# A change to a kernel

A Trainium2 kernel in raw Bass. Each change is traced through the code before it is run; then its result is given, and at the end why.

## The inputs

From the reference program:

~~~python
D_MODEL = 1024
BATCH = 1
SEQ = 512
DEPTH = 2
CTX_LEN = 256
GRID_W = 64
N_MIXERS = 4
MLP_HIDDEN = 4 * D_MODEL
N_MOD = 6
NORM_EPS = 1e-6
NEG_INF = -1e30
ATTN_HEADS = 16
ATTN_KV_HEADS = 4
ATTN_GROUP = ATTN_HEADS // ATTN_KV_HEADS
HEAD_DIM = D_MODEL // ATTN_HEADS
WINDOW = 128
ATTN_BLOCK = 128
ROPE_BASE = 10000.0
ROPE_AXIS_DIM = HEAD_DIM // 2
ROPE_FREQS = ROPE_AXIS_DIM // 2
GLA_HEADS = 4
GLA_KEY_DIM = D_MODEL // 2
GLA_VAL_DIM = D_MODEL
GLA_DK = GLA_KEY_DIM // GLA_HEADS
GLA_DV = GLA_VAL_DIM // GLA_HEADS
GLA_GATE_RANK = 16
GLA_TAU = 16.0
SCAN_CHUNK = 64
RWKV_HEAD_SIZE = 64
RWKV_HEADS = D_MODEL // RWKV_HEAD_SIZE
RWKV_DECAY_RANK = 64
RWKV_AAA_RANK = 64
RWKV_GATE_RANK = 128
RWKV_LN_EPS = 64e-5
L2_EPS = 1e-12
HGRN_EXPAND = 128
HGRN_HEADS = D_MODEL // HGRN_EXPAND
HGRN_FORGET_DIM = HGRN_HEADS * HGRN_EXPAND
HGRN_IN_DIM = D_MODEL // HGRN_HEADS
N_ATTN_LAYERS = (DEPTH + 3) // N_MIXERS
N_GLA_LAYERS = (DEPTH + 2) // N_MIXERS
DEPTH_2 = 1
CHUNK = 64
def setup_inputs(seed=0):
    out = dict(first_inputs(seed))
    for name, value in second_inputs(seed + 1).items():
        if name != "x":
            out[name + "_2"] = value
    return out
def setup_inputs(seed=0):
    import zlib
    import numpy as np
    out = dict(_drawn_inputs(seed))
    spreads = {}
    factors = {'g_post_mix': 3.098,
     'g_pre_mlp': 3.933,
     'g_post_mlp': 3.417,
     'attn_sink': 8.0,
     'gla_g_norm': 5.267,
     'mix_norm_gain_2': 5.508,
     'b_gate_2': 8.0,
     'q_gain_2': 8.0,
     'k_gain_2': 8.0,
     'rel_bias_2': 7.785,
     'ssm_lambda_re_2': 188.592,
     'ssm_lambda_im_2': 10.226,
     'ssm_log_step_2': 3.302,
     'ssm_b_re_2': 23.326,
     'ssm_b_im_2': 21.641,
     'ssm_c_re_2': 23.464,
     'ssm_c_im_2': 23.508,
     'b_glu_2': 36.629,
     'group_bias_2': 64.0,
     'expert_bias_2': 64.0,
     'ffn_norm_gain_2': 8.0}
    for name, (base, spread) in spreads.items():
        noise = np.random.default_rng([zlib.crc32(name.encode()), seed]).standard_normal(out[name].shape)
        drawn = base * np.exp(spread * noise) if base else spread * noise
        out[name] = jnp.asarray(drawn.astype(out[name].dtype))
    for name, factor in factors.items():
        out[name] = (out[name] * factor).astype(out[name].dtype)
    return out
~~~

## The kernel

This version passes the check below. Parts that the changes do not touch are left out, as marked.

~~~python
from contextlib import ExitStack
import concourse.bass as bass
import numpy as np
from concourse import mybir
F32 = mybir.dt.float32
FR = mybir.dt.float32r
I32 = mybir.dt.int32
ALU = mybir.AluOpType
ACT = mybir.ActivationFunctionType
AX = mybir.AxisListType
P = 128
D = 1024
# ... lines 13 to 43 left out
def schedule():
# ... lines 45 to 47 left out
    def dense(name, col, which=0, row=0):
        tiles.append((True, name, which, row, col))
# ... lines 50 to 52 left out
    for t in (8, 9, 0, 1, 2, 3, 4, 5, 6, 7, 10, 11):
        dense("attn_w_qkv", t * P)
        for _ in range(rides_after(t)):
            mod(0, next(rides))
    dense("attn_w_o", 0)
    for t in range(KT):
        if t < KT - 1:
            dense("attn_w_o", (t + 1) * P)
        for _ in range(3 if t < 4 else 2):
            mod(0, next(rides))
    for i in range(MLP_STEPS):
        for t in range(16):
            if t < 8:
                dense("w_mlp_in", (8 * i + t) * P)
            else:
                dense("w_mlp_out", (t - 8) * P, row=i * D)
            if t < 12:
                mod(1, 12 * i + t)
    for h in range(-1, GLA_HEADS):
        if h + 1 < GLA_HEADS:
            dense("gla_w_in", 512 + (h + 1) * P)
            dense("gla_w_in", (h + 1) * P)
        if h >= 0:
            for v in range(2):
                dense("gla_w_in", 2 * D + h * GLA_DV + v * P)
        if h + 1 < GLA_HEADS:
            for v in range(2):
                dense("gla_w_in", D + (h + 1) * GLA_DV + v * P)
    for t in range(KT):
        dense("gla_w_o", t * P)
    for i in range(MLP_STEPS):
        for t in range(KT):
            dense("w_mlp_in", (8 * i + t) * P, 1)
        for t in range(KT):
            dense("w_mlp_out", t * P, 1, i * D)
    for t in range(4):
        dense("w_in_2", 1536 + t * P)
    for half in range(2):
        for t in (2 * half, 2 * half + 1):
            dense("w_in_2", t * P)
            dense("w_in_2", 512 + t * P)
        for t in (2 * half, 2 * half + 1):
            dense("w_in_2", 1024 + t * P)
    for t in range(16):
        dense("w_in_2", 2048 + t * P)
    for t in range(2):
        dense("w_glu_2", 2 * t * P)
    for t in range(KT):
        dense("w_branch_2", t * P)
    for t in range(KT):
        dense("w_out_2", t * P)
    for g in range(EXPERT_GROUPS):
        for e in range(EXPERTS_PER):
            for name in ("w_e_gate_2", "w_e_up_2"):
                for t in range(2):
                    dense(name, t * P, EXPERTS_PER * g + e)
        for t in range(KT):
            dense("w_e_down_2", t * P, 0, g * D)
    return tiles
class At:
    def __init__(self, kinds):
        self.kinds = kinds
        self.u = self.d = self.n = 0
        self.it = None
        self.per = (0, 0, 0)
    def enter(self, it, u, d, n):
        self.it, self.per = it, (u, d, n)
    def leave(self, trips):
        self.u += (trips - 1) * self.per[0]
        self.d += (trips - 1) * self.per[1]
        self.n += (trips - 1) * self.per[2]
        self.it, self.per = None, (0, 0, 0)
    def next_dense(self):
        self.u += 1
        self.d += 1
        self.to_dense()
    def to_dense(self):
        while self.u < len(self.kinds) and not self.kinds[self.u]:
            self.u += 1
    def _times(self, static, per, mod):
        if self.it is None or per == 0:
            return static
        assert per % mod == 0
        return self.it * (per // mod) + static
    def tile(self, add=1):
        return self._times(self.u // RING + add, self.per[0], RING)
    def landed(self):
        if self.it is None:
            return 16 * (self.u // RING + 1)
        return self.it * (16 * (self.per[0] // RING)) + 16 * (self.u // RING + 1)
    def dense(self, add):
        return self._times(self.d + add, self.per[1], 1)
    def group(self, add=1):
        return self._times(self.n + add, self.per[2], 1)
    def bank_uses(self):
        return self._times(self.n // BANKS, self.per[2], BANKS)
def parts_of(tokens):
    return [(0, LAT, 0), (LAT, T, 1)] if tokens == T else [(0, LAT, 0)]
def cuts_of(tokens):
    return [(0, 384), (384, 768)] if tokens == T else [(0, 512)]
# ... lines 153 to 158 stand in the diff
    QUADS = []
    for c in range(CELLS):
        QUADS += [(c, 0), (c, 1)] + [(c - 1, 4), (c - 1, 5)] * (c > 0) + [(c, 2), (c, 3)]
    QUADS += [(CELLS - 1, 4), (CELLS - 1, 5)]
    with ctx:
        sem_cache = {}
        def sem(name):
            if name not in sem_cache:
                sem_cache[name] = ctx.enter_context(nc.semaphore(name))
            return sem_cache[name]
        def sb(stack, name, shape, dt=F32):
            return stack.enter_context(nc.sbuf_tensor(name, shape, dt))
        X = sb(ctx, "X", [P, KT, T])
        with ExitStack() as s0:
            PT = sb(s0, "PT", [P, PT_RING, 512])
            QB = sb(s0, "QB", [P, 2, 4, P], FR)
            SPREAD = sb(s0, "SPREAD", [P, 4, P])
            RC = sb(s0, "RC", [P, 2, 2, P])
            RCT = sb(s0, "RCT", [64, 512])
            RCS = sb(s0, "RCS", [64, 16])
            OU = sb(s0, "OU", [P, 2, 2, P])
        with ExitStack() as s7:
            PAIRS = sb(s7, "PAIRS", [P, KT, T])
        with ExitStack() as s9:
            G = sb(s9, "G", [P, 2, CELLS, KT, P], FR)
            HTOK = sb(s9, "HTOK", [P, 2, LAT // P, D], FR)
            HT = sb(s9, "HT", [P, 2, KT, P], FR)
        with ExitStack() as s10:
            GPLACE = sb(s10, "GPLACE", [P, 2, CELLS, KT, P])
            MW1 = sb(s10, "MW1", [P, 2, 4, TILE], FR)
        HH = sb(ctx, "HH", [P, KT, T], FR)
        HL = sb(ctx, "HL", [P, KT, T], FR)
        with ExitStack() as s8:
            A2F = sb(s8, "A2F", [P, 2, KT, T])
        A2 = sb(ctx, "A2", [P, 2, KT, T], FR)
        AH, AL = A2[:, 0, :, :], A2[:, 1, :, :]
        with ExitStack() as s11:
            MRAW = sb(s11, "MRAW", [P, ERING, TILE])
        RAW = sb(ctx, "RAW", [P, RING, TILE])
        WH = sb(ctx, "WH", [P, WRING, TILE], FR)
        WL = sb(ctx, "WL", [P, WRING, TILE], FR)
        TQ = sb(ctx, "TQ", [P, 2, T])
        TR = sb(ctx, "TR", [P, T])
        VECS = sb(ctx, "VECS", [P, NVEC])
        ROWS = sb(ctx, "ROWS", [P, NROW])
        CONST = sb(ctx, "CONST", [P, 4 * P])
        MOD = sb(ctx, "MOD", [P, 96, 2])
        MODT = sb(ctx, "MODT", [P, 20, 2])
        AMP = sb(ctx, "AMP", [P, 4, KT, 2])
        GATE = sb(ctx, "GATE", [P, 4, KT, 2])
        EPSV = sb(ctx, "EPSV", [P, 1])
        QUARTER = sb(ctx, "QUARTER", [P, 1])
        SSMP = sb(ctx, "SSMP", [P, 13, 16])
        NIL = sb(ctx, "NIL", [P, 1])
        IDENT, ONES, SWAP, HALVES = (CONST[:, i * P:(i + 1) * P] for i in range(4))
        def s6_small():
            return (3 * KT * 20 + 14 * 16 + 64 + 8 + 8 + P + 16 + 16 + 24 + 32 + 8 + 8 + 8 + 32 + 32)
        def vec(name, i=0, n=1):
            at = VEC[name][0] + i
            return VECS[:, at:at + n]
        with ExitStack() as s1:
            KDH = sb(s1, "KDH", [P, KV_HEADS, T], FR)
            KDL = sb(s1, "KDL", [P, KV_HEADS, T], FR)
            VF = sb(s1, "VF", [P, T // P, KV_HEADS, 2 * HD])
            COND = sb(s1, "COND", [P, 2, D])
            MPROD = sb(s1, "MPROD", [P, D])
            COS = sb(s1, "COS", [P, LAT])
            SIN = sb(s1, "SIN", [P, LAT])
            BAND = sb(s1, "BAND", [P, 3 * P])
            BANDF = sb(s1, "BANDF", [P, 2, P], FR)
            IDF = sb(s1, "IDF", [P, P], FR)
            TOP = sb(s1, "TOP", [P, 2, GROUP])
            SHIFT = sb(s1, "SHIFT", [P, 2, GROUP], FR)
            SINKS = sb(s1, "SINKS", [P, GROUP, GROUP])
            PICK = sb(s1, "PICK", [P, P], FR)
            DELTA = sb(s1, "DELTA", [P, 2, GROUP, GROUP])
            NEGSINK = sb(s1, "NEGSINK", [P, KV_HEADS, GROUP])
            SINKD = sb(s1, "SINKD", [P, KV_HEADS, GROUP, GROUP])
            COLS = sb(s1, "COLS", [P, 2])
        with ExitStack() as s3:
# ... lines 239 to 248 left out
            S = sb(s3, "S", [P, 4, GLA_DV])
# ... lines 250 to 393 left out
        hi_done = sem("weight_high")
# ... lines 395 to 425 left out
        def split_high(act, at, nxt):
# ... lines 427 to 432 left out
            nxt.next_dense()
# ... lines 434 to 437 left out
        def split_low(dve, nxt):
            if nxt.u >= NRING:
                return
            w = nxt.d % WRING
            dve.wait_ge(hi_done, nxt.dense(1))
            dve.tensor_tensor(WL[:, w, :], RAW[:, nxt.u % RING, :], WH[:, w, :].bitcast(F32), ALU.subtract
                              ).then_inc(raw_done[nxt.u % RING], 1)
            nxt.next_dense()
# ... lines 446 to 471 left out
        def feature_tiles_by_k(pe, at, xh, xl, cuts, ready, tiles=1, also=None):
            todo = []
            for t in range(tiles):
                at.to_dense()
# ... lines 476 to 508 left out
        def keep_clock(pe, n, out):
            for _ in range(n):
# ... lines 511 to 626 left out
        def after(name, per=1, base=0):
            return lambda e, k: e.wait_ge(sem(name), base + per * (k + 1))
        def Xk(tokens):
            return lambda k: X[:, k, 0:tokens]
        def Yk(tokens):
            return lambda k: Y[:, k, 0:tokens]
        def blocks():
            out, first = [], 0
            for g in range(KV_HEADS):
                for b in (0, 1, 4, 2, 3, 5):
                    near = [kb for kb in (b - 1, b, b + 1) if 0 <= kb < LAT // P] if b < LAT // P else []
                    keys = near + [4, 5]
                    out.append((len(out), g, b, near, keys, first))
                    first += len(keys)
            return out
        WORK = blocks()
        def values_through(n):
            return WORK[n][5] + len(WORK[n][4])
        def queries(g, b):
            return A2[:, :, 2 * g:2 * g + 2, b * P:(b + 1) * P]
        def rope_splits(r):
            return 2 * (r + 1)
        block = ctx.enter_context(nc.Block())
        @block.sync
        def _(sp):
            sp.dma_start(COND[:, :, :], a["cond"]).then_inc(sem("cond_landed"), 16)
            sp.dma_start(VECS[:, :], a["vec"]).then_inc(loads, 16)
            sp.dma_start(CONST[:, :], a["const"]).then_inc(loads, 16)
            sp.dma_start(ROWS[:, :], a["row"]).then_inc(loads, 16)
            for i in range(RING):
                sp.dma_start(RAW[:, i, :], a["stream"][i]).then_inc(raw_full[i], 16)
            for k in range(KT):
                sp.dma_start(X[:, k, :], a["x"][:, k, :]).then_inc(sem(f"x_landed{k // 4}"), 16)
            sp.dma_start(COS[:, :], a["rope"][:, 0:LAT]).then_inc(rope_loads, 16)
            sp.dma_start(SIN[:, :], a["rope"][:, LAT:2 * LAT]).then_inc(rope_loads, 16)
            sp.dma_start(BAND[:, :], a["rope"][:, 2 * LAT:]).then_inc(rope_loads, 16)
            rounds = NRING // RING
            with sp.Fori(1, rounds) as r:
                for i in range(RING):
                    sp.wait_ge(raw_done[i], r)
                    sp.dma_start(RAW[:, i, :], a["stream"][bass.ds(r * RING + i, 1)].rearrange("o p n -> (o p) n")
                                 ).then_inc(raw_full[i], 16)
            for t in range(RING * rounds, NRING):
                sp.wait_ge(raw_done[t % RING], t // RING)
                sp.dma_start(RAW[:, t % RING, :], a["stream"][t]).then_inc(raw_full[t % RING], 16)
            sp.wait_ge(sem("route"), ROUTE_CELLS)
            group_of = [sp.value_load(GROUP_OF[0:1, c:c + 1], min_val=0, max_val=EXPERT_GROUPS - 1) for c in range(CELLS)]
            for i in range(RING):
                sp.wait_ge(raw_done[i], RING_USES[i])
            for i, (c, kind) in enumerate(QUADS):
                for t in range(4):
                    j = 4 * i + t
                    if j == RING:
                        sp.wait_ge(mm_done, DENSE_GROUPS)
                    if j >= ERING:
                        sp.wait_ge(sem("expert_taken"), j - ERING + 1)
                    tile = a["stream"][bass.ds(group_of[c] * GROUP_TILES + (NRING + 4 * kind + t), 1)]
                    sp.dma_start(MRAW[:, j % ERING, :], tile.rearrange("o p n -> (o p) n")).then_inc(expert_landed[j % ERING], 16)
            for k in range(KT):
                sp.wait_ge(sem("quad_read"), len(QUADS) + k + 1)
                sp.dma_start(out_d[:, k, :], X[:, k, 0:LAT]).then_inc(sem("stored"), 16)
            sp.wait_ge(sem("stored"), 16 * KT)
        @block.gpsimd
        def _(pool):
            pool.memset(EPSV[:, :], EPS).then_inc(sem("eps_set"), 1)
            pool.memset(QUARTER[:, :], TWO_PI / 4.0).then_inc(sem("eps_set"), 1)
            pool.memset(VF[:, :, :, HD:2 * HD], 1.0).then_inc(sem("eps_set"), 1)
            norm_wait(pool, "post0", "x", KT)
            for k in range(KT):
                pool.memset(Y[:, k, :], 0.0).then_inc(sem("y_zero"), 1)
            norm_wait(pool, "post2", "x", KT)
            for k in range(KT):
                pool.memset(Y[:, k, 0:LAT], 0.0).then_inc(sem("y_zero"), 1)
            pool.wait_ge(sem("ssm_prep"), SSM_PREP)
            def outputs_scaled(i):
                pool.wait_ge(sem(f"ssm_mats{i % 2}"), 16 * (i // 2 + 1))
                if i:
                    pool.wait_ge(sem("ssm_out"), i)
                for c, f in ((0, 11), (1, 5)):
                    pool.tensor_scalar(TQ[:, 0:2, LAT + c * P:LAT + (c + 1) * P], MATS[:, i % 2, 2:4, :],
                                       PV(f)[:, i:i + 1], None, ALU.mult).then_inc(sem("c_steps"), 1)
                pool.wait_ge(sem("c_steps"), 2 * i + 2)
                pool.tensor_tensor(CM(0), CM(0), CM(3), ALU.add).then_inc(sem("ssm_c"), 1)
# ... lines 710 to 717 stand in the diff
                pool.tensor_scalar(SELT[:, c, :], DROW, SLOT[:, c:c + 1], None, ALU.is_equal).then_inc(sem("slots_picked"), 1)
        @block.tensor
        def _(pe):
            at = At(kinds)
            c768, c512 = cuts_of(T), cuts_of(LAT)
            pe.wait_ge(loads, 16 * NLOADS)
            for k in range(KT):
                norm_sum(pe, "pre0", T, k)
            at.u = 16
            def rotate(r, back):
                if r >= 2:
                    pe.wait_ge(sem("rope_sine"), 2 * (r - 2) + 1)
                wait_read(pe, at, back)
                wait_read(pe, at, back - 1)
                pe.matmul(XP[:, r % 2, :], SWAP, TQ[:, r % 2, 0:LAT], start=True, stop=True).then_inc(sem("rope_swapped"), 1)
            feature_tiles_by_k(pe, at, HH, HL, c768, norm_ready("pre0", T), 2)
            rotate(0, 4)
            for r in range(2, 10):
                at.to_dense()
                feature_tile(pe, at, HH, HL, c768)
                rotate(r - 1, 4)
            rotate(9, 2)
            at.to_dense()
            token_tiles(pe, at, T // P, 2)
            def row_scores(n, g, b, near, c):
                i, (e, j) = 4 * n + c, divmod(c, 2)
                p = i % 2
                if i >= 2:
                    pe.wait_ge(sem("row_max"), i - 1)
                if c == 0 and n:
                    pe.wait_ge(sem("rows_low"), n)
                q = A2[:, e, 2 * g + j, b * P:(b + 1) * P]
                if near:
                    w = P * len(near)
                    pe.matmul(DP[:, 2 * p, 512 - w:512], q, KDH[:, g, near[0] * P:(near[-1] + 1) * P], start=True, stop=False)
                    if b > 0:
                        pe.matmul(DP[:, 2 * p, 512 - w:512 - w + P], IDF[:, :], BANDF[:, 0, :], start=False,
                                  stop=(b == LAT // P - 1))
                    if b < LAT // P - 1:
                        pe.matmul(DP[:, 2 * p, 512 - P:512], IDF[:, :], BANDF[:, 1, :], start=False, stop=True)
                pe.matmul(DP[:, 2 * p + 1, 0:CTX], q, KDH[:, g, LAT:T], start=True, stop=True).then_inc(sem("scored"), 1)
            def turn_rows(n):
                pe.wait_ge(sem("sink_term"), n + 1)
                for c in range(GROUP):
                    last = pe.transpose(DP[:, 1 + c // 2 * 2, 256 + c % 2 * P:384 + c % 2 * P], SPREAD[:, c, :], IDENT)
                last.then_inc(sem("rows_turned"), 1)
            def key_scores(n, g, b, near, kt, s):
                if s >= 2:
                    pe.wait_ge(sem("exponentials"), s - 1)
                out = XP[:, s % 2, :].rearrange("p (e j n) -> p e j n", e=2, j=2)
                keys = slice(kt * P, (kt + 1) * P)
                pe.matmul(out, KDH[:, g, keys], queries(g, b), start=True, stop=False)
                edge = (kt - b) if kt < LAT // P and b < LAT // P else 0
                rows = XP[:, s % 2, :].rearrange("p (c n) -> p c n", c=4)
                last = pe.matmul(rows, KDL[:, g, keys], QB[:, n % 2, :, :], start=False, stop=(edge == 0))
                if edge:
                    last = pe.matmul(rows, BANDF[:, 0 if edge < 0 else 1, :], IDF[:, :].unsqueeze(1).to_broadcast((P, 4, P)),
                                     start=False, stop=True)
                last.then_inc(sem("keyed"), 1)
            def weighted_values(n, g, kt, s, stop):
                pe.wait_ge(sem("exponentials"), s + 1)
                pe.matmul(XP[:, 2 + n % 2, :], VF[:, kt, g, :], PT[:, s % PT_RING, :], start=False, stop=stop).then_inc(sem("attended"), 1)
            for b in range(BANKS):
                wait_read(pe, at, b + 1)
            pe.wait_ge(sem("rope_low"), rope_splits(9))
            pe.wait_ge(sem("band_ready"), 2 + KV_HEADS)
            pe.wait_ge(sem("sink_steps"), 9)
            for n in range(2):
                for c in range(GROUP):
                    row_scores(n, *WORK[n][1:4], c)
                if n == 0:
                    turn_rows(0)
            pe.wait_ge(sem("eps_set"), 3)
            for n, g, b, near, keys, first in WORK:
                pe.wait_ge(sem("rows_low"), n + 1)
                pe.wait_ge(sem("queries_copied"), 2 * n + 2)
                for i, kt in enumerate(keys):
                    key_scores(n, g, b, near, kt, first + i)
                if n + 1 < len(WORK):
                    turn_rows(n + 1)
# ... lines 798 to 806 left out
            for t in range(KT):
                at.to_dense()
# ... lines 809 to 812 left out
            for it in range(MLP_STEPS):
                for t in range(2 * KT):
                    at.to_dense()
# ... lines 816 to 1195 left out
        def _(act):
            at, nxt = At(kinds), At(kinds)
            nxt.to_dense()
# ... lines 1199 to 1738 left out
        def _(dve):
            at, nxt = At(kinds), At(kinds)
            nxt.to_dense()
# ... lines 1742 to 1781 left out
            split_low(dve, nxt)
            split_low(dve, nxt)
# ... lines 1784 to 1805 left out
            def mods(n):
                for _ in range(n):
# ... lines 1808 to 1811 left out
            split_low(dve, nxt)
            groups(2)
            split_low(dve, nxt)
            groups(2)
            dve.wait_ge(rope_loads, 48)
            for r in range(2, 10):
                rope(r - 2)
                rope_low(r - 2)
                if r > 2:
                    split_low(dve, nxt)
# ... lines 1822 to 1825 left out
            split_low(dve, nxt)
# ... lines 1827 to 1886 left out
            split_low(dve, nxt)
            dve.wait_ge(mods_read, 2)
            groups(2)
            for t in range(KT):
                split_low(dve, nxt)
# ... lines 1892 to 1904 left out
            split_low(dve, nxt)
            norm_scale(dve, "pre1", Xk(T), T, amp(1), shift(0, 3))
            for it in range(MLP_STEPS):
# ... lines 1908 to 1913 left out
                for t in range(2 * KT):
                    if it or t not in (0, 2):
                        split_low(dve, nxt)
                    for c in range(2):
                        i = 2 * t + c
                        wait_group(dve, at)
                        if t < KT:
# ... lines 1921 to 1924 left out
                            if it == 0 and i == 1:
                                split_low(dve, nxt)
# ... lines 1927 to 1962 left out
            split_low(dve, nxt)
# ... lines 1964 to 2033 left out
            def forward_slot(h, i):
                more = h + 1 < GLA_HEADS
                if i == 0 and more:
                    gate_logs(h + 1, 0)
                    split_low(dve, nxt)
                if i == 1:
                    if more:
                        split_low(dve, nxt)
# ... lines 2042 to 2046 left out
                if i == 3:
                    split_low(dve, nxt)
                    if more:
                        gate_logs(h + 1, 1)
                if i == 4:
                    split_low(dve, nxt)
                    if h:
                        out_gated(h - 1)
                if i == 5:
# ... lines 2056 to 2058 left out
                    split_low(dve, nxt)
            def backward_slot(h, i):
                if i == 0:
                    gate_weighed(h, 1)
                    split_low(dve, nxt)
# ... lines 2064 to 2131 left out
            for _ in range(2):
                split_low(dve, nxt)
# ... lines 2134 to 2149 left out
            for t in range(KT):
                if t:
                    split_low(dve, nxt)
# ... lines 2153 to 2157 left out
            split_low(dve, nxt)
            norm_scale(dve, "pre3", Xk(LAT), LAT, amp(3), shift(1, 3))
            for it in range(MLP_STEPS):
# ... lines 2161 to 2164 left out
                for t in range(2 * KT):
                    if it or t not in (0, 2):
                        split_low(dve, nxt)
                    wait_group(dve, at)
                    if t < KT:
# ... lines 2170 to 2173 left out
                        if it == 0 and t == 0:
                            split_low(dve, nxt)
# ... lines 2176 to 2189 left out
            split_low(dve, nxt)
# ... lines 2191 to 2210 left out
            for t in range(4):
                if t:
                    split_low(dve, nxt)
# ... lines 2214 to 2234 left out
                dve.reciprocal(st[:, 6:8], st[:, 4:6]).then_inc(sem("denominator2"), 1)
                dve.wait_ge(sem("denominator2"), u + 1)
                dve.tensor_tensor(PB2[:, u % 2, :, 0:w], PB2[:, u % 2, :, 0:w], st[:, 6:8].unsqueeze(2).to_broadcast((P, 2, w)),
                                  ALU.mult).then_inc(sem("probabilities2"), 1)
            def mixed_low2(u):
                p, b = u // 4, u % 4
                dve.wait_ge(sem("mixed_high2"), u + 1)
                dve.tensor_tensor(AL[:, p, b * P:(b + 1) * P], XP[:, 2 + u % 2, 0:P], AH[:, p, b * P:(b + 1) * P].bitcast(F32),
                                  ALU.subtract).then_inc(sem("mixed_low2"), 1)
            for half in range(2):
                for i in range(4):
                    split_low(dve, nxt)
                    groups(1)
                split_low(dve, nxt)
                for i in range(4):
                    dve.wait_ge(sem("head_rstd"), 4 * half + i + 1)
                    wait_read(dve, at, 4 - i)
                    qk = QK2(2 * half + i // 2, i % 2)
                    dve.scalar_tensor_tensor(qk, qk, vec(("q_gain", "k_gain")[i % 2]), RS[:, i, :], ALU.mult, ALU.mult
                                             ).then_inc(sem("head_normed"), 1)
                groups(4)
                at.u, at.d = at.u + 1, at.d + 1
                split_low(dve, nxt)
            maxima2(0)
            for u in range(16):
                if u + 1 < 16:
                    maxima2(u + 1)
                normalise2(u)
                if u >= 2:
                    mixed_low2(u - 2)
            mixed_low2(14)
            mixed_low2(15)
            dve.wait_ge(sem("ssm_trig0"), 2)
            prep(dve.tensor_tensor(PV(8), PV(2), PV(8), ALU.mult))
            prep(dve.tensor_tensor(PV(7), PV(2), PV(7), ALU.mult))
            prep(dve.tensor_scalar(PV(8), PV(8), -1.0, None, ALU.add))
            prep(dve.tensor_tensor(PV(9), lre, lre, ALU.mult))
            prep(dve.tensor_tensor(PV(10), lim, lim, ALU.mult))
            prep(dve.tensor_tensor(PV(9), PV(9), PV(10), ALU.add))
            prep(dve.reciprocal(PV(10), PV(9)))
            prep(dve.tensor_tensor(PV(4), PV(8), lre, ALU.mult))
            prep(dve.tensor_tensor(PV(5), PV(7), lim, ALU.mult))
            prep(dve.tensor_tensor(PV(4), PV(4), PV(5), ALU.add))
            prep(dve.tensor_tensor(PV(11), PV(4), PV(10), ALU.mult))
            prep(dve.tensor_tensor(PV(4), PV(7), lre, ALU.mult))
            prep(dve.tensor_tensor(PV(5), PV(8), lim, ALU.mult))
            prep(dve.tensor_tensor(PV(4), PV(4), PV(5), ALU.subtract))
            prep(dve.tensor_tensor(PV(12), PV(4), PV(10), ALU.mult))
            prep(dve.tensor_scalar(PV(5), PV(12), -1.0, None, ALU.mult))
            assert steps[0] == SSM_PREP
            def ssm_y(t):
                dve.wait_ge(sem("ssm_out"), 4 * (t + 1))
                dve.scalar_tensor_tensor(UT(t), UT(t), vec("ssm_d", t), XP[:, 2 + t % 2, :].rearrange("p (a n) -> p a n", a=2),
                                         ALU.mult, ALU.add).then_inc(sem("ssm_y"), 1)
            def turned(i):
                dve.wait_ge(sem("ssm_driven"), i + 1)
                dve.wait_ge(sem("ssm_trig"), 2 * i + 2)
                if i:
                    dve.wait_ge(sem("ssm_products"), 4 * i)
                sin, cos = TRIG[:, i % 2, 0, :], TRIG[:, i % 2, 1, :]
                for k, (w, q) in enumerate([(0, cos), (1, sin), (1, cos), (0, sin)]):
                    dve.tensor_tensor(PR[:, k, :], XP[:, w, :], q, ALU.mult).then_inc(sem("ssm_turned"), 1)
                dve.wait_ge(sem("ssm_turned"), 4 * i + 4)
                for z, op in ((0, ALU.add), (1, ALU.subtract)):
                    dve.tensor_tensor(TQ[:, z, 0:LAT], PR[:, 2 * z, :], PR[:, 2 * z + 1, :], op).then_inc(sem("ssm_v"), 1)
                dve.wait_ge(sem("ssm_v"), 2 * i + 2)
                for z in range(2):
                    dve.tensor_tensor_scan(TQ[:, z, 0:LAT], PV(2)[:, i:i + 1].to_broadcast((P, LAT)), TQ[:, z, 0:LAT], 0.0,
                                           ALU.mult, ALU.add).then_inc(sem("ssm_z"), 1)
                dve.wait_ge(sem("ssm_z"), 2 * i + 2)
                if i:
                    dve.wait_ge(sem("ssm_out"), i)
                for k, (z, q) in enumerate([(0, cos), (1, sin), (0, sin), (1, cos)]):
                    dve.tensor_tensor(TURNED(k), TQ[:, z, 0:LAT].rearrange("p (a n) -> p a n", a=2),
                                      q.rearrange("p (a n) -> p a n", a=2), ALU.mult).then_inc(sem("ssm_products"), 1)
            def turns(i):
                dve.wait_ge(sem("turn_scaled"), i + 1)
                dve.tensor_scalar(TR[:, 0:LAT], TURN[:, :], MAGIC, MAGIC, ALU.add, ALU.subtract
                                  ).then_inc(sem("turn_steps"), 1)
                dve.wait_ge(sem("turn_steps"), i + 1)
# ... lines 2315 to 2323 stand in the diff
                    ssm_y(i // 4 - 1)
            ssm_y(3)
            for t in range(4):
                dve.wait_ge(sem("ssm_out"), 16)
                pr = PR[:, t, :].rearrange("p (a n) -> p a n", a=2)
                dve.wait_ge(sem("ssm_y"), t + 1)
                dve.tensor_tensor(pr, UT(t), UT(t), ALU.mult).then_inc(sem("gelu_inner"), 1)
                dve.wait_ge(sem("gelu_inner"), 3 * t + 1)
                dve.tensor_scalar(PR[:, t, :], PR[:, t, :], 0.044715, 1.0, ALU.mult, ALU.add).then_inc(sem("gelu_inner"), 1)
                dve.wait_ge(sem("gelu_inner"), 3 * t + 2)
                dve.tensor_tensor(pr, pr, UT(t), ALU.mult).then_inc(sem("gelu_inner"), 1)
            for t in range(4):
                dve.wait_ge(sem("gelu_sigmoid"), t + 1)
                pr = PR[:, t, :].rearrange("p (a n) -> p a n", a=2)
                dve.tensor_tensor(UT(t), UT(t), pr, ALU.mult).then_inc(sem("z_made"), 1)
            for t in range(4):
                dve.wait_ge(sem("z_high"), t + 1)
                dve.tensor_tensor(AL[:, 2 * t:2 * t + 2, LAT:T], UT(t), AH[:, 2 * t:2 * t + 2, LAT:T].bitcast(F32),
                                  ALU.subtract).then_inc(sem("z_low"), 1)
            for t in range(2):
                split_low(dve, nxt)
                for jj in range(2):
                    j = 2 * t + jj
                    wait_read(dve, at, 0)
                    pr = PR[:, j, :].rearrange("p (a n) -> p a n", a=2)
                    dve.tensor_tensor(pr, pr, UT(j), ALU.mult).then_inc(sem("ssm_gated"), 1)
                    at.n += 1
                at.u, at.d = at.u + 1, at.d + 1
            for j in range(4):
                dve.wait_ge(sem("z_high"), 4 + j + 1)
                dve.tensor_tensor(AL[:, 4 + j, 0:LAT], PR[:, j, :], AH[:, 4 + j, 0:LAT].bitcast(F32), ALU.subtract
                                  ).then_inc(sem("z_low"), 1)
            for t in range(KT):
                split_low(dve, nxt)
                if t >= 1:
                    dve.wait_ge(sem("merged_low"), t)
                for half in range(2):
                    wait_group(dve, at)
                    out = TQ[:, t % 2, 0:LAT] if half == 0 else TR[:, 0:LAT]
                    dve.tensor_tensor(out, DP[:, bank(at), :], GATES[:, 8 * half + t, :], ALU.mult
                                      ).then_inc(bank_free[bank(at)], 1)
                    at.n += 1
                at.u, at.d = at.u + 1, at.d + 1
                wait_read(dve, at, 1)
                wait_read(dve, at, 2)
                dve.tensor_tensor(TQ[:, t % 2, 0:LAT], TQ[:, t % 2, 0:LAT], TR[:, 0:LAT], ALU.add).then_inc(sem("merged"), 1)
                dve.wait_ge(sem("merged_high"), t + 1)
                dve.tensor_tensor(HL[:, t, 0:LAT], TQ[:, t % 2, 0:LAT], HH[:, t, 0:LAT].bitcast(F32), ALU.subtract
                                  ).then_inc(sem("merged_low"), 1)
            def add_to_x(t):
                dve.tensor_tensor(X[:, t, 0:LAT], DP[:, bank(at), :], X[:, t, 0:LAT], ALU.add
                                  ).then_inc(bank_free[bank(at)], 1)
            for t in range(KT):
                split_low(dve, nxt)
                wait_group(dve, at)
                add_to_x(t)
                at.n, at.u, at.d = at.n + 1, at.u + 1, at.d + 1
                if t >= 2:
                    norm_add(dve, "ffn", LAT, t - 1)
            norm_add(dve, "ffn", LAT, KT - 1)
            dve.wait_ge(sem("router_split"), 1)
            dve.tensor_tensor(RWL[:, :], RW[:, :], RWH[:, :].bitcast(F32), ALU.subtract).then_inc(sem("router_split"), 1)
            steps = [0]
            def route(ins):
                ins.then_inc(sem("route"), 1)
                steps[0] += 1
                dve.wait_ge(sem("route"), steps[0])
            route(dve.scalar_tensor_tensor(TRI[:, :], IOTA[:, 0:P], 1.0, IDENT, ALU.mult, ALU.mult, accum_out=PIDX[:, 0:1]))
            route(dve.tensor_scalar(TRI[:, :], IOTA[:, 0:P], PIDX[:, 0:1], None, ALU.is_gt))
            route(dve.tensor_scalar(SLOT[:, 0:4], IOTA[:, 0:LAT:P], PIDX[:, 0:1], None, ALU.add))
            route(dve.tensor_scalar(SLOT[:, 4:8], SLOT[:, 0:4], float(LAT), None, ALU.add))
            norm_scale(dve, "ffn", Xk(LAT), LAT, lambda k, s: vec("ffn_gain", k), nil)
            def r4(i):
                return RT[:, i, 0:16].rearrange("p (m g) -> p m g", g=4)
            def r1(i):
                return RT[:, i, 0:4].unsqueeze(2)
            def over4(i):
                return RT[:, i, 0:4].unsqueeze(2).to_broadcast((P, 4, 4))
            pref = PREF[:, :].unsqueeze(1).to_broadcast((P, 4, 4))
            def first_of(src, top, out):
# ... lines 2404 to 2521 left out
def kernel(**inputs):
# ... lines 2523 to 2525 left out
    w = {
        "w_mod": x["w_mod"], "attn_w_qkv": x["attn_w_qkv"], "attn_w_o": x["attn_w_o"], "w_mlp_in": x["w_mlp_in"],
        "w_mlp_out": x["w_mlp_out"], "gla_w_in": x["gla_w_in"], "gla_w_o": x["gla_w_o"], "w_in_2": x["w_in_2"],
# ... lines 2529 to 2531 left out
    tiles = schedule()
    stream = np.zeros((len(tiles), P, TILE), np.float32)
    for i, (_, name, which, row, col) in enumerate(tiles):
# ... lines 2535 to 2537 left out
        elif name == "w_mod":
            stream[i] = w[name][which, :, col:col + P].T
        else:
            stream[i] = w[name][which, row:row + D, col:col + P].reshape(KT, P, P).transpose(1, 0, 2).reshape(P, TILE)
# ... lines 2542 to 2603 left out
~~~

## The check

Each version is built for the chip and then run in the instruction-level simulator with its race detector on. The run must end, and the outputs must be finite and agree with the reference within bounds. A version can fail by a data race, a semaphore race, a deadlock, NaN or inf, wrong values, a read of memory that it has not written, or a refusal by the build. The simulator fills memory that was never written with NaN and refuses most reads of bytes that still belong to an earlier tile. The race detector takes semaphore waits and drains, with what follows from them, as order. Queue order serves between TensorE's matmuls and transposes, except in the row-tile case below; on another engine it does not order a compute instruction's write after an earlier compute instruction's read, whatever the distance. It also counts as data races, when nothing orders them, two engines on one PSUM bank and 32-partition quadrant, reads included; two matmuls from different row tiles of one tiling mode into one bank and quadrant; and two Pool instructions in which different Q7 cores both read or both write the same 16 partitions, the cores being counted from each operand's start partition. A wait on an engine's compute instruction covers its earlier compute instructions. Most reads of SBUF or PSUM bytes last written under another tensor's name are refused, padding included.

## Change 1, to the kernel above

~~~diff
--- before.py
+++ after.py
@@ -153,6 +153,7 @@
 def backbone_kernel(nc, a, out_d):
     ctx = ExitStack()
     kinds = [t[0] for t in schedule()]
+    STAGES = [(name, which) for dense, name, which, _, _ in schedule() if dense]
     NRING = len(kinds) - EXPERT_GROUPS * GROUP_TILES
     RING_USES = [len(range(i, NRING, RING)) for i in range(RING)]
     DENSE_SPLITS = sum(kinds[:NRING])
@@ -710,8 +711,14 @@
                 pool.tensor_tensor(CM(2), CM(1), CM(2), ALU.subtract).then_inc(sem("ssm_c"), 1)
                 pool.wait_ge(sem("ssm_c"), 3 * i + 1)
                 pool.tensor_scalar(CM(3), CM(0), -1.0, None, ALU.mult).then_inc(sem("ssm_c"), 1)
+            nxt = At(kinds)
+            nxt.to_dense()
+            while nxt.d < STAGES.index(("w_in_2", 0)) + 13:
+                nxt.next_dense()
             for i in range(16):
                 outputs_scaled(i)
+                if i < 15:
+                    split_low(pool, nxt)
             pool.wait_ge(sem("route_exp"), 3)
             pool.wait_ge(sem("router_made"), 5)
             for c in range(CELLS):
@@ -2315,9 +2322,11 @@
                 dve.tensor_tensor(TURN[:, :], TURN[:, :], TR[:, 0:LAT], ALU.subtract).then_inc(sem("ssm_turns"), 1)
             turns(0)
             for i in range(16):
-                split_low(dve, nxt)
                 if i < 15:
+                    nxt.next_dense()
                     turns(i + 1)
+                else:
+                    split_low(dve, nxt)
                 turned(i)
                 groups(1)
                 if i % 4 == 0 and i:
~~~

### Trace

1. Hunks, in order.
   - Setup: adds `STAGES`, a host list of (name, which) for dense tiles. No memory is touched.
   - Pool: builds its own `nxt`, advances it until `nxt.d` reaches `STAGES.index(("w_in_2", 0)) + 13`, then calls `split_low(pool, nxt)` for i = 0..14. This reads RAW and WH, writes WL, waits on `hi_done` and increments `raw_done`.
   - DVE: for i < 15 `nxt.next_dense()` replaces `split_low`; at i = 15 `split_low` stays.

2. Legality on Pool. The instruction is `tensor_tensor(WL[:, w, :], RAW[...], WH[...].bitcast(F32), ALU.subtract)`. All three operands are SBUF, and the Trainium skill's GPSIMD page bars that engine only from PSUM. `tensor_tensor` on Pool already appears in `outputs_scaled`. Each operand starts at partition 0, so every Q7 core keeps its own 16 partitions. This closes.

3. The base index, from `schedule()`. Dense tiles: 12 qkv, 8 `attn_w_o`, 64 first MLP (four steps of 16), 24 `gla_w_in`, 8 `gla_w_o`, 64 second MLP. The sum is 180, so the index is 180 and Pool starts at d = 193. `w_in_2` has 4 + 12 + 16 = 32 tiles, 180..211; then 2 + 8 + 8 = 18 more reach 230 ring splits.

4. Where does the DVE cursor stand when its SSM loop starts? Printed `split_low` calls:
   - 2 at the top, 2 around `groups(2)`, 7 for r > 2, 1 after: 12.
   - 1, then 8 over KT, then 1: 22.
   - First MLP: 14 + 1 in step 0, 48 in the rest: 85. Then 1: 86.
   - GLA: forward slots 5, 5, 5, 3, backward 4: 108. Then `range(2)`: 110.
   - 7 from `if t`, 1: 118. Second MLP 63: 181. Then 1: 182.
   - 3 from the `range(4)` loop: 185. Two halves of 4 + 1 + 1: 197.

   So DVE enters the loop at d = 197, that is base + 17.

5. Check on that count. The loop takes 16 more, reaching 213; the later calls are 2 + 8 + 8 = 18, reaching 231 against 230 tiles. The surplus call meets `if nxt.u >= NRING: return`. The count agrees with a lead of one tile.

6. Does Pool's 193 cover what DVE gave up? DVE skips 197..211 and splits 212 at i = 15. Pool handles 193..207. Tiles 193..196 are thus split twice, and 208..211 are never split under their own number.

7. Pool trips.
   - i = 0: d = 193, waits `hi_done >= 194`. The tile due is 197, for which DVE waited 198.
   - i = 7: d = 200, waits 201 instead of 205.
   - i = 14: d = 207, waits 208 instead of 212.

   Each wait is four tiles weak. DVE's own split of 196 already waited for `hi_done >= 197` and precedes `ssm_prep`, so Pool's first four waits are met on arrival.

8. Could the slot numbers hide this? RING and WRING stand in left-out lines. If both divide 4, slots coincide and `raw_done` totals are kept, but Pool then reads RAW and WH slots which ACT and the DMA refill for a tile four later, without the `hi_done` value that marks it complete. If they do not divide 4, Pool rewrites other WL slots and increments other `raw_done` counters, releasing RAW refills early and leaving later ones short. In both cases `hi_done` no longer separates ACT's WH write and the RAW load from Pool's read.

9. Could other waits supply that order? Pool holds `ssm_prep`, `ssm_mats` and, for i > 0, `ssm_out >= i`. Through PE and DVE these reach ACT's trig steps, yet ACT's `split_high` placement is left out. No printed line ties Pool's read to `hi_done` for tile 197 + i, nor PE's reads of WL to Pool's rewrite.

10. Semaphore and hang side. Duplicate increments for 193..196 follow DVE's increments through `ssm_prep`, so order among them holds. A shortage for 208..211 could stall PE where slots differ, but only after the unordered accesses.

11. Forecast. The start index is four tiles low. The first fault met should be Pool's split reading WH or RAW, or rewriting WL, unordered with ACT, the refill DMA or PE: a data race. Wrong values or a stall rank behind it, since they depend on ring sizes and schedule.

Verdict before the run: it fails with a data race (chance of passing: 6 in 100).

### Result

The version failed with a data race.

~~~text
RaceCondition: Single-core race (core 0)
READ(RAW) without proper synchronization with prior op WRITE(RAW) that updates weight_landed1 to 1184, but this READ only waited on weight_landed1 >= 1168. The prior op is SDMA packets on HWDGE queue of SP (qSPDynamicHW) engines 0,1,2,3,4,5,6,7,8,9,10,11,12,13,14,15 (#308 on engine 0).
Prior Instruction I-91 :  SP DMACopy out=[dt.float32@RAW_set+1024:[[4096, 128], [1, 1024]], R64[SP_bcreg0_lo:SP_bcreg0_hi]] in=[dt.float32@in_stream_set:R[SP_tmp_89][[1024, 128], [1, 1024]], R64[SP_bcreg0_lo:SP_bcreg0_hi]] queue=qSPDynamicHW mode=Copy oob_is_err=True cce_op=AluOpType.bypass single_packet=False ant_dge_precooked=True  update:S[weight_landed1]+=16
Current Instruction I-1583 :  PL TensorTensor wait:S[weight_high]>=194 out=[dt.float32r@WL_set+1024:[[2048, 128], [1, 1024]]] in=[dt.float32@RAW_set+1024:[[4096, 128], [1, 1024]], dt.float32@WH_set+1024:[[2048, 128], [1, 1024]]] op=AluOpType.subtract  update:S[weight_taken1]++1
~~~

## Trying a fix

Step 6 found it: `+ 13` starts Pool at d = 193, hence `weight_high >= 194`. That wait orders the slot 1 load counted by 1168, not I-91's refill to 1184, four ring tiles later. Pool must start at DVE's cursor, 197, which is base 180 plus 17.

~~~diff
--- before.py
+++ after.py
@@ -714,5 +714,5 @@
             nxt = At(kinds)
             nxt.to_dense()
-            while nxt.d < STAGES.index(("w_in_2", 0)) + 13:
+            while nxt.d < STAGES.index(("w_in_2", 0)) + 17:
                 nxt.next_dense()
             for i in range(16):
~~~

Pool then splits 197 to 211, exactly the tiles DVE skips, and DVE resumes at 212. Each Pool split waits for its own `hi_done` count, so each tile again has one split and one `raw_done` increment. The risk is in left-out lines: DVE may have drawn other order from the 15 `hi_done` waits it lost, or PE may need a tile before `outputs_scaled` lets Pool reach it. Neither looks likely. Chance of passing: 80 in 100.

The patched version passed the check.

The run confirms that `+ 17` closes the reported race and that no fault behind it fails the check; the patched version was not run on a chip. It cures the fault: each Pool split now waits for its own tile's `hi_done` count, and the move of 15 splits to Pool stays whole. The try's "Neither looks likely" was a guess at left-out lines; the pass bears it out for the simulator.

## Why change 1 failed

The rule that decides the case follows from the message: here a read of RAW needs a wait, its own or through ACT's `hi_done`, that reaches the full count of the load that fills it. The Trainium skill's DMA page likewise says that only the full count means the data has landed. Pool's wait was for tile 193, which DVE had already split and released, so the load of 197 could be filling the same slot. Before the change DVE's own split of 197 waited for `hi_done` at 198, which stood for that load and for ACT's write of WH. A chip has the same missing order, which also lets the subtract run before ACT writes WH for 197; no run on a chip shows the corruption.

The trace in hindsight. The forecast of a data race was right. Steps 3, 4 and 6 decided it and hold: the message confirms the start at 193, and the pass of the patched version supports the cursor at 197, a count that rested partly on left-out lines. Step 8's open question is settled by the message's row strides, 4096 for RAW and 2048 for WH and WL with tiles of 1024: RING = 4 and WRING = 2, so slots coincide and its first branch holds. The stall that step 10 made conditional on differing slots therefore falls away, since 193..207 and 197..211 increment the same `raw_done` counters. Step 11 listed several pairs; the reported one is RAW against the refill DMA. Its WH and WL pairs were not named in the message, and the patched version has none reported.

To carry over. When part of a ring's consumption moves to another engine with its own cursor, recount the old engine's calls up to that point and compare the new start number. An offset that is wrong by a multiple of the ring size selects the right slots but waits for the wrong tile.
